# A change to a kernel

A Trainium2 kernel in raw Bass. Each change is traced through the code before it is run; then its result is given, and at the end why.

## The inputs

From the reference program:

~~~python
D_MODEL = 1024
BATCH = 1
SEQ = 256
DEPTH = 2
N_MIXERS = 2
N_CONV_LAYERS = (DEPTH + 1) // 2
N_ATTN_LAYERS = DEPTH // 2
D_FF = 2816
CONV_WIDTH = 3
HEAD_DIM = 64
N_Q_HEADS = D_MODEL // HEAD_DIM
N_KV_HEADS = 4
GROUP = N_Q_HEADS // N_KV_HEADS
WINDOW = 128
BLOCK = 128
ROPE_THETA = 10000.0
RMS_EPS = 1e-6
kernel_name = "hybrid_shortconv_swa_sink_macaron"
_drawn_inputs = setup_inputs
def setup_inputs(seed: int = 0) -> dict:
    key = jax.random.key(seed)
    ks = jax.random.split(key, 20)
    D, F = D_MODEL, D_FF
    qkv_w = (N_Q_HEADS + 2 * N_KV_HEADS) * HEAD_DIM
    def nrm(k, shape, fan_in):
        return jax.random.normal(k, shape, jnp.float32) * (fan_in ** -0.5)
    def gain(k, shape):
        return 1.0 + 0.05 * jax.random.normal(k, shape, jnp.float32)
    x = jax.random.normal(ks[0], (BATCH, SEQ, D), jnp.float32)
    positions = jnp.broadcast_to(jnp.arange(SEQ, dtype=jnp.int32)[None, :], (BATCH, SEQ))
    return {
        "x": x,
        "positions": positions,
        "ln_ff1": gain(ks[1], (DEPTH, D)),
        "w_ff1_in": nrm(ks[2], (DEPTH, D, 2 * F), D),
        "w_ff1_out": nrm(ks[3], (DEPTH, F, D), F),
        "ln_mix": gain(ks[4], (DEPTH, D)),
        "ln_ff2": gain(ks[5], (DEPTH, D)),
        "w_ff2_in": nrm(ks[6], (DEPTH, D, 2 * F), D),
        "w_ff2_out": nrm(ks[7], (DEPTH, F, D), F),
        "conv_w_in": nrm(ks[8], (N_CONV_LAYERS, D, 3 * D), D),
        "conv_kernel": nrm(ks[9], (N_CONV_LAYERS, CONV_WIDTH, D), CONV_WIDTH),
        "conv_w_out": nrm(ks[10], (N_CONV_LAYERS, D, D), D),
        "attn_w_qkv": nrm(ks[11], (N_ATTN_LAYERS, D, qkv_w), D),
        "attn_sinks": 0.5 * jax.random.normal(ks[12], (N_ATTN_LAYERS, N_Q_HEADS), jnp.float32),
        "attn_w_o": nrm(ks[13], (N_ATTN_LAYERS, N_Q_HEADS * HEAD_DIM, D), N_Q_HEADS * HEAD_DIM),
        "ln_final": gain(ks[14], (D,)),
    }
def setup_inputs(seed=0):
    import zlib
    import numpy as np
    out = dict(_drawn_inputs(seed))
    spreads = {}
    factors = {'attn_sinks': 8.0}
    for name, (base, spread) in spreads.items():
        noise = np.random.default_rng([zlib.crc32(name.encode()), seed]).standard_normal(out[name].shape)
        drawn = base * np.exp(spread * noise) if base else spread * noise
        out[name] = __import__('jax').numpy.asarray(drawn.astype(out[name].dtype))
    for name, factor in factors.items():
        out[name] = (out[name] * factor).astype(out[name].dtype)
    return out
~~~

## The kernel

This version passes the check below. Parts that the changes do not touch are left out, as marked.

~~~python
from contextlib import ExitStack
import math
import numpy as np
import concourse.bass as bass
from concourse import mybir
F32 = mybir.dt.float32
F32R = mybir.dt.float32r
I32 = mybir.dt.int32
ALU = mybir.AluOpType
ACT = mybir.ActivationFunctionType
AX = mybir.AxisListType
P = 128
D = 1024
SEQ = 256
NT = SEQ // P
KD = D // P
F = 2816
UNIT = 256
NJ = F // UNIT
W = 512
HALF = KD // 2
HD = 64
NKV = 4
NQ = 16
EPS = 1e-6
THETA = 10000.0
NEG = -3.4028234663852886e38
FF, CONV, ATTN = "ff", "conv", "attn"
STAGES = [FF, CONV, FF, FF, ATTN, FF]
IN_UNITS = {FF: NJ, CONV: 3 * D // W, ATTN: (NQ + 2 * NKV) * HD // W}
OUT_UNITS = {FF: NJ, CONV: D // UNIT, ATTN: D // UNIT}
IN_BASE = [sum(IN_UNITS[k] for k in STAGES[:s]) for s in range(len(STAGES) + 1)]
OUT_BASE = [sum(OUT_UNITS[k] for k in STAGES[:s]) for s in range(len(STAGES) + 1)]
FF_INDEX = {0: 0, 2: 1, 3: 2, 5: 3}
WARM_UP = 18
PIECES = 4
LOOP_FROM, LOOP_TURNS = 2, 4
Q = 32
CONV_COLS = [D, 2 * D, D + W, 2 * D + W, 0, W]
ATTN_COLS = [NQ * HD, 0, W]
GAIN_ROWS = len(STAGES) * KD
CONV_ROWS = 3 * KD
def two_pi_parts(count, bits):
    parts, rest = [], 2 * math.pi
    for _ in range(count - 1):
        _, e = math.frexp(rest)
# ... lines 47 to 51 left out
def attention_group(g):
    chunk, r = divmod(g, 6)
    if r < 2:
        return 0, list(range(8 * chunk + r, 8 * chunk + 8, 2))
    first = 8 * chunk + (0, 1, 4, 5)[r - 2]
    return 1, [first, first + 2]
GROUPS = 12
BATCH_LAST = [1, 5, 7, 11]
def exps_through(g):
    return sum(len(attention_group(n)[1]) for n in range(g + 1))
def late_out_at(n, kt):
    return 4 * (n - 2) + 2 * kt
def rope_writes(n):
    return 4 * n if n <= 2 else 8 + 2 * (n - 2)
def build(nc, x_in, positions, ln_ff1, w_ff1_in, w_ff1_out, ln_mix, ln_ff2, w_ff2_in, w_ff2_out,
# ... lines 67 to 70 left out
    gains = [ln_ff1, ln_mix, ln_ff2]
    with ExitStack() as ctx:
        def sb(name, shape, dt=F32):
            return ctx.enter_context(nc.sbuf_tensor(name, shape, dt))
        def sem(name):
            return ctx.enter_context(nc.semaphore(name))
        raw_in = sb("raw_in", [P, KD, W])
        raw_out = sb("raw_out", [P, 2, D])
        in_hi = sb("in_hi", [P, 2, KD, W], F32R)
        in_lo = sb("in_lo", [P, 2, KD, W], F32R)
# ... lines 81 to 83 left out
        xT_hi = sb("xT_hi", [P, KD, SEQ], F32R)
        xT_lo = sb("xT_lo", [P, KD, SEQ], F32R)
# ... lines 86 to 91 left out
        scratch = sb("scratch", [P, 6656])
        ident = sb("ident", [P, P])
        band = sb("band", [P, 2 * P])
        rows = sb("rows", [GAIN_ROWS + CONV_ROWS, P])
        cols = sb("cols", [P, GAIN_ROWS + CONV_ROWS])
# ... lines 97 to 108 left out
        minus_half = sb("minus_half", [P, 1])
        warm = sb("warm", [P, 1])
# ... lines 111 to 123 left out
        PAD = SEQ + 2
        z_feat = scratch[:, 2048:2048 + KD * PAD].rearrange("p (k n) -> p k n", k=KD)
# ... lines 126 to 132 left out
        kT = scratch[:, 4608:5632].rearrange("p (h n) -> p h n", h=NKV)
        pT = scratch[:, 5632:6656].rearrange("p (s n) -> p s n", s=2)
        hT_f = scratch[:, 6144:6656].rearrange("p (k n) -> p k n", k=2)
        g_fin = scratch[:, 0:D]
        fin = scratch[:, D:3 * D].rearrange("p (t n) -> p t n", t=NT)
        acc = [[ctx.enter_context(nc.psum_tensor(f"acc{t}{h}", [P, W], F32)) for h in range(2)] for t in range(NT)]
        proj = [ctx.enter_context(nc.psum_tensor(f"proj{t}", [P, W], F32)) for t in range(NT)]
        tp = [ctx.enter_context(nc.psum_tensor(f"tp{i}", [P, W], F32)) for i in range(2)]
        tp4 = [b[:, :].rearrange("p (k n) -> p k n", k=HALF) for b in tp]
        scores = [acc[0], proj]
        pT_ps = [acc[1][0], tp[0]]
        o_ps = [acc[1][1], tp[1]]
        oT_ps = [0, 1, 0, 0]
        x_landed = [sem(f"x_landed{t}") for t in range(NT)]
        rows_landed = sem("rows_landed")
        pos_landed = sem("pos_landed")
        g_fin_landed = sem("g_fin_landed")
        in_landed = [sem(f"in_landed{q}") for q in range(PIECES)]
        out_landed = [sem(f"out_landed{h}") for h in range(2)]
# ... lines 152 to 155 left out
        proj_done = sem("proj_done")
# ... lines 157 to 160 left out
        xT_ps = sem("xT_ps")
        gained = sem("gained")
        xT_hi_done = sem("xT_hi_done")
        xT_lo_done = sem("xT_lo_done")
# ... lines 165 to 174 left out
        consts_ready = sem("consts_ready")
        cols_ps = sem("cols_ps")
        cols_ready = sem("cols_ready")
# ... lines 178 to 180 left out
        pads_ready = sem("pads_ready")
# ... lines 182 to 210 left out
        stored = sem("stored")
        def gain_of(m, half):
            layer, which = divmod(m, 3)
            at = (2 * which + layer) * KD + half * HALF
            return cols[:, at:at + HALF].unsqueeze(2).to_broadcast([P, HALF, P])
        block = ctx.enter_context(nc.Block())
        @block.sync
        def _(sp):
            def load_in(u, s, col, up=None, pieces=range(PIECES)):
                src = w_in[s].rearrange("(k p) n -> p k n", p=P)
                for q in pieces:
                    if not isinstance(u, int) or u >= 1:
                        sp.wait_ge(in_lo_done, PIECES * (u - 1) + q + 1)
                    ks = slice(2 * q, 2 * q + 2)
                    if up is None:
                        sp.dma_start(raw_in[:, ks, :], src[:, ks, bass.ds(col, W)]).then_inc(in_landed[q], 32)
                    else:
                        for n, at in enumerate((col, up)):
                            sp.dma_start(raw_in[:, ks, n * UNIT:(n + 1) * UNIT],
                                         src[:, ks, bass.ds(at, UNIT)]).then_inc(in_landed[q], 16)
            def load_out(o, s, row):
                for h in range(2):
                    if not isinstance(o, int) or o >= 1:
                        sp.wait_ge(out_lo_done, 2 * (o - 1) + h + 1)
                    sp.dma_start(raw_out[:, h, :], w_out[s][bass.ds(row + h * P, P), :]).then_inc(out_landed[h], 16)
            def first_in(s):
                if s == len(STAGES):
                    return
                col = {FF: 0, CONV: CONV_COLS[0], ATTN: ATTN_COLS[0]}[STAGES[s]]
                load_in(IN_BASE[s], s, col, F if STAGES[s] == FF else None)
            sp.dma_start(x[:, 0, :], x_in[0, 0:P, :]).then_inc(x_landed[0], 16)
            load_in(0, 0, 0, F, (0, 1))
            sp.dma_start(x[:, 1, :], x_in[0, P:2 * P, :]).then_inc(x_landed[1], 16)
            load_in(0, 0, 0, F, (2, 3))
            load_in(1, 0, UNIT, F + UNIT)
            sp.dma_start(sink[:, :], attn_sinks[0].partition_broadcast(P)).then_inc(pos_landed, 16)
            sp.dma_start(freq[:, :], inv_freq).then_inc(pos_landed, 16)
            with nc.allow_non_contiguous_dma(reason="256 positions, four bytes each"):
                sp.dma_start(pos_i[:, :], positions[0].rearrange("(t p) -> p t", p=P)).then_inc(pos_landed, 16)
            for s, kind in enumerate(STAGES):
                u, o = IN_BASE[s], OUT_BASE[s]
                if kind == FF:
                    if s > 0:
                        load_in(u + 1, s, UNIT, F + UNIT)
                    load_out(o, s, 0)
                    with sp.Fori(1, NJ - 1) as j:
                        load_in(u + 1 + j, s, (j + 1) * UNIT, (j + 1) * UNIT + F)
                        load_out(o + j, s, j * UNIT)
                    first_in(s + 1)
# ... lines 260 to 287 left out
        def _(pool):
            pool.memset(ident[:, :], 0.0).then_inc(ident_ready, 1)
            pool.wait_ge(ident_ready, 1)
            pool.affine_select(out=ident[:, :], in_=ident[:, :], compare_op=ALU.not_equal, fill=1.0, base=0,
                               pattern=[[-1, P]], channel_multiplier=1).then_inc(ident_ready, 1)
            pool.memset(minus_half[:, :], -0.5).then_inc(consts_ready, 1)
            pool.memset(band[:, :], 0.0).then_inc(consts_ready, 1)
            pool.wait_ge(consts_ready, 2)
            pool.affine_select(out=band[:, :], in_=band[:, :], compare_op=ALU.is_ge, fill=NEG, base=-1,
                               pattern=[[1, 2 * P]], channel_multiplier=-1).then_inc(consts_ready, 1)
            pool.wait_ge(consts_ready, 3)
            pool.affine_select(out=band[:, :], in_=band[:, :], compare_op=ALU.is_ge, fill=NEG, base=P,
                               pattern=[[-1, 2 * P]], channel_multiplier=1).then_inc(consts_ready, 1)
            pool.memset(z_feat[:, :, 0:2], 0.0).then_inc(pads_ready, 1)
            def rope_sums(n):
                heads = NKV if n < 2 else 8
                a = rope_cos[:, 0:heads * HD].rearrange("p (h e d) -> p h e d", h=heads, e=2)
                b = rope_sin[:, 0:heads * HD].rearrange("p (h e d) -> p h e d", h=heads, e=2)
                pool.wait_ge(rope_ab, n + 1)
                if n >= 4:
                    pool.wait_ge(qk_ps, n - 1)
                if n < 2:
                    dst = kd_tok[:, n, :].rearrange("p (h c e d) -> p c h e d", h=heads, c=2, e=2)
                    dsts = [dst[:, 0], dst[:, 1]]
                else:
                    dsts = [q_tok[:, n % 2, :].rearrange("p (h e d) -> p h e d", h=heads, e=2)]
                for to in dsts:
                    pool.tensor_tensor(to[:, :, 0, :], a[:, :, 0, :], b[:, :, 1, :], ALU.subtract).then_inc(rope_out, 1)
                    pool.tensor_tensor(to[:, :, 1, :], a[:, :, 1, :], b[:, :, 0, :], ALU.add).then_inc(rope_out, 1)
            for m in range(len(STAGES) + 1):
                for t in range(NT):
                    i = 2 * m + t
                    pool.wait_ge(sq_ready, i + 1)
                    pool.tensor_scalar(mean_sq[:, i:i + 1], sq_sum[:, i:i + 1], 1.0 / D, EPS,
                                       ALU.mult, ALU.add).then_inc(mean_ready, 1)
                    pool.wait_ge(mean_ready, i + 1)
                    pool.tensor_tensor(rstd[:, i:i + 1], mean_sq[:, i:i + 1], minus_half[:, :],
                                       ALU.pow).then_inc(rstd_ready, 1)
                if m < len(STAGES) and STAGES[m] == ATTN:
                    for n in range(6):
                        rope_sums(n)
        @block.scalar
        def _(act):
            def split_in(u, slot, pieces):
                for q in pieces:
                    act.wait_ge(in_landed[q], 32 * (u + 1))
                    if q == 0 and (not isinstance(u, int) or u >= 2):
                        act.wait_ge(proj_done, 2 * (u - 1))
                    act.activation(in_hi[:, slot, 2 * q:2 * q + 2, :], raw_in[:, 2 * q:2 * q + 2, :],
                                   ACT.Copy).then_inc(in_hi_done, 1)
            def split_out(o, slot, halves=(0, 1)):
                for h in halves:
                    act.wait_ge(out_landed[h], 16 * (o + 1))
                    if h == 0 and (not isinstance(o, int) or o >= 2):
                        act.wait_ge(out_used, o - 1)
                    act.activation(out_hi[:, slot, h, :], raw_out[:, h, :], ACT.Copy).then_inc(out_hi_done, 1)
            def split_late_out(s, n, halves=(0, 1)):
                slot = (IN_BASE[s + 1] - 1) % 2
                for h in halves:
                    act.wait_ge(out_landed[h], 16 * (OUT_BASE[s] + n + 1))
                    if h == 0:
                        act.wait_ge(proj_done, 2 * IN_BASE[s + 1])
                    k = late_out_at(n, h)
                    act.activation(in_hi[:, slot, k:k + 2, :],
                                   raw_out[:, h, :].rearrange("p (k n) -> p k n", k=2), ACT.Copy).then_inc(out_hi_done, 1)
            def norm_hi(m, t):
                for half in range(2):
                    act.wait_ge(gained, 4 * m + 2 * t + half + 1)
                    act.activation(xT_hi[:, half * HALF:(half + 1) * HALF, t * P:(t + 1) * P],
                                   pair[:, half, :].rearrange("p (k n) -> p k n", k=HALF),
                                   ACT.Copy).then_inc(xT_hi_done, 1)
            def squares(m, t):
                if m == 0:
                    act.wait_ge(x_landed[t], 16)
                else:
                    act.wait_ge(x_ready, 4 * (m - 1) + 2 * t + 2)
                i = 2 * m + t
                if i >= 1:
                    act.wait_ge(sq_ready, i)
                act.activation(gated[:, :], x[:, t, :], ACT.Square, accum_out=sq_sum[:, i:i + 1]).then_inc(sq_ready, 1)
            def silu(c, u, t, first_of=None):
                act.wait_ge(proj_done, 2 * u + t + 1)
                if first_of is not None:
                    act.wait_ge(rstd_ready, 2 * first_of + t + 1)
                    act.wait_ge(sq_ready, 2 * first_of + 2)
                act.activation(silu_buf[:, t, :], proj[t][:, 0:UNIT], ACT.Silu,
                               scale=rstd_col[0][:, t:t + 1]).then_inc(silu_done, 1)
            def hidden_hi(f, j, slot):
                act.wait_ge(hT_moved, (NJ - 1) * f + j + 1)
                act.activation(hT_hi[:, slot, :, :], hT_f[:, :, :], ACT.Copy).then_inc(hT_hi_done, 1)
            def last_hidden_hi(f, slot):
                act.wait_ge(hT_ps, f + 1)
                act.activation(hT_hi[:, slot, :, :].rearrange("p k n -> p (k n)"), tp[0][:, :],
                               ACT.Copy).then_inc(hT_hi_done, 1)
            for n, g in enumerate(gains):
                act.dma_start(rows[n * 2 * KD:(n + 1) * 2 * KD, :],
                              g.rearrange("l (k p) -> (l k) p", p=P)).then_inc(rows_landed, 16)
            act.dma_start(rows[GAIN_ROWS:GAIN_ROWS + CONV_ROWS, :],
                          conv_kernel[0].rearrange("w (k p) -> (w k) p", p=P)).then_inc(rows_landed, 16)
            rstd_col = [None]
            split_in(0, 0, (0,))
            norm_hi(0, 0)
            split_in(0, 0, (1, 2, 3))
            norm_hi(0, 1)
            squares(0, 0)
            squares(0, 1)
            for s, kind in enumerate(STAGES):
                u, o, m = IN_BASE[s], OUT_BASE[s], s
                rstd_col[0] = rstd[:, 2 * m:2 * m + 2]
                next_u = IN_BASE[s + 1] if s + 1 < len(STAGES) else None
                if kind == FF:
                    f, c = FF_INDEX[s], NJ * FF_INDEX[s]
                    if s > 0 and STAGES[s - 1] != FF:
                        act.wait_ge(out_used, o)
                    split_in(u + 1, (u + 1) % 2, (0, 1))
                    silu(c, u, 0, m)
                    split_in(u + 1, (u + 1) % 2, (2, 3))
                    silu(c, u, 1, m)
                    split_out(o, o % 2)
                    if s == 3:
# ... lines 408 to 410 left out
                    def middle(j, par):
                        silu(c + j, u + j, 0)
                        hidden_hi(f, j - 1, (c + par + 1) % 2)
                        split_in(u + j + 1, (u + par + 1) % 2, (0, 1, 2))
                        silu(c + j, u + j, 1)
                        split_in(u + j + 1, (u + par + 1) % 2, (3,))
                        split_out(o + j, (o + par) % 2)
# ... lines 418 to 442 left out
                    def z_to_features(half, t):
                        act.wait_ge(z_ps, 2 * half + t + 1)
                        act.activation(z_feat[:, half * HALF:(half + 1) * HALF, 2 + t * P:2 + (t + 1) * P],
                                       tp4[t], ACT.Copy).then_inc(z_feat_ready, 1)
                    def y_hi_conv(half, t):
                        act.wait_ge(y_f_ready, 2 * half + t + 1)
                        act.activation(y_hi[:, half * HALF:(half + 1) * HALF, t * P:(t + 1) * P],
                                       pair[:, t, :].rearrange("p (k n) -> p k n", k=HALF),
                                       ACT.Copy).then_inc(y_hi_done, 1)
                    def unit(q, pieces):
                        split_in(u + q, (u + q) % 2, pieces)
# ... lines 454 to 482 left out
                    def v_rows(t):
                        act.wait_ge(proj_done, 2 * u + t + 1)
                        act.wait_ge(rstd_ready, 2 * m + t + 1)
                        act.activation(v_tok[:, t, :], proj[t][:, 256:512], ACT.Copy,
                                       scale=rstd_col[0][:, t:t + 1]).then_inc(v_ready, 1)
                    def qk_out(n):
                        act.wait_ge(qk_ps, n + 1)
                        t = n % 2
                        to = kT[:, :, t * P:(t + 1) * P] if n < 2 else \
                            qT[:, HALF * (n // 2 - 1):HALF * (n // 2), t * P:(t + 1) * P]
                        act.activation(to, tp4[t], ACT.Copy).then_inc(qkT_ready, 1)
# ... lines 494 to 501 left out
                    def sink_exps(b):
                        half, t = divmod(b, 2)
                        hs = slice(8 * half, 8 * half + 8)
                        act.wait_ge(sink_arg_ready, b + 1)
                        act.activation(sink_exp[:, t, hs], sink_arg[:, t, hs], ACT.Exp).then_inc(sink_exp_done, 1)
                    def probs_out(g):
                        act.wait_ge(probT_ps, g + 1)
                        if g >= 2:
                            act.wait_ge(pv_done, g - 1)
                        act.activation(pT[:, g % 2, :], pT_ps[g // 6][:, :], ACT.Copy).then_inc(probT_ready, 1)
                    def y_hi_attn(b):
                        act.wait_ge(o_ps_T, b + 1)
                        half, t = divmod(b, 2)
                        act.activation(y_hi[:, half * HALF:(half + 1) * HALF, t * P:(t + 1) * P],
                                       tp4[oT_ps[b]], ACT.Copy).then_inc(y_hi_done, 1)
                    def next_piece(q):
                        split_in(next_u, next_u % 2, (q,))
# ... lines 519 to 578 left out
        def _(dve):
            steps = [0]
            def step(instruction):
                instruction.then_inc(vec_step, 1)
                steps[0] += 1
                dve.wait_ge(vec_step, steps[0])
            def split_in(u, slot, pieces):
                for q in pieces:
                    dve.wait_ge(in_hi_done, PIECES * u + q + 1)
                    dve.tensor_tensor(in_lo[:, slot, 2 * q:2 * q + 2, :], raw_in[:, 2 * q:2 * q + 2, :],
                                      in_hi[:, slot, 2 * q:2 * q + 2, :].bitcast(F32),
                                      ALU.subtract).then_inc(in_lo_done, 1)
            def split_out(o, slot, halves=(0, 1)):
                for h in halves:
                    dve.wait_ge(out_hi_done, 2 * o + h + 1)
                    dve.tensor_tensor(out_lo[:, slot, h, :], raw_out[:, h, :], out_hi[:, slot, h, :].bitcast(F32),
                                      ALU.subtract).then_inc(out_lo_done, 1)
            def split_late_out(s, n, halves=(0, 1)):
                slot = (IN_BASE[s + 1] - 1) % 2
# ... lines 598 to 615 left out
            def norm_lo(m, t):
                norm_gain(m, t)
                norm_rest(m, t)
            def norm_gain(m, t):
                for half in range(2):
                    n = 4 * m + 2 * t + half
                    dve.wait_ge(xT_ps, n + 1)
                    if n >= 2:
                        dve.wait_ge(xT_lo_done, n - 1)
                    dve.tensor_tensor(pair[:, half, :].rearrange("p (k n) -> p k n", k=HALF), tp4[half],
                                      gain_of(m, half), ALU.mult).then_inc(gained, 1)
            def norm_rest(m, t):
                for half in range(2):
                    n = 4 * m + 2 * t + half
                    ks, ts = slice(half * HALF, (half + 1) * HALF), slice(t * P, (t + 1) * P)
                    dve.wait_ge(xT_hi_done, n + 1)
                    dve.tensor_tensor(xT_lo[:, ks, ts], pair[:, half, :].rearrange("p (k n) -> p k n", k=HALF),
                                      xT_hi[:, ks, ts].bitcast(F32), ALU.subtract).then_inc(xT_lo_done, 1)
            def hidden(c, t, after=None):
                dve.wait_ge(silu_done, 2 * c + t + 1)
                if after is not None:
                    dve.wait_ge(*after)
                dve.scalar_tensor_tensor(out=hid_buf[:, t, :], in0=proj[t][:, UNIT:2 * UNIT],
                                         scalar=rstd_col[0][:, t:t + 1], in1=silu_buf[:, t, :],
                                         op0=ALU.mult, op1=ALU.mult).then_inc(h_ready, 1)
            def move_hidden(c):
                dve.wait_ge(h_ready, 2 * c + 2)
                for b in range(P // Q):
                    for a in range(P // Q):
                        last = dve.transpose(
                            hT_f[a * Q:(a + 1) * Q, :, :].rearrange("p k (t n) -> p k t n", t=NT)[:, :, :, b * Q:(b + 1) * Q],
                            hid_buf[b * Q:(b + 1) * Q, :, :].rearrange("p t (k n) -> p k t n", k=2)[:, :, :, a * Q:(a + 1) * Q])
                last.then_inc(hT_moved, 1)
            def hidden_lo(c, slot):
                dve.wait_ge(hT_hi_done, c + 1)
                dve.tensor_tensor(hT_lo[:, slot, :, :], hT_f[:, :, :],
                                  hT_hi[:, slot, :, :].bitcast(F32), ALU.subtract).then_inc(hT_lo_done, 1)
            def last_hidden_lo(c, slot):
                dve.wait_ge(hT_hi_done, c + 1)
                dve.tensor_tensor(hT_lo[:, slot, :, :].rearrange("p k n -> p (k n)"), tp[0][:, :],
                                  hT_hi[:, slot, :, :].rearrange("p k n -> p (k n)").bitcast(F32),
                                  ALU.subtract).then_inc(hT_lo_done, 1)
            def rope_angles():
# ... lines 659 to 670 left out
                step(dve.scalar_tensor_tensor(out=turns[:, :, :], in0=angle[:, :, :], scalar=-1.0,
                                              in1=angle[:, :, :], op0=ALU.mult, op1=ALU.max))
                dve.tensor_scalar(turns[:, :, :], turns[:, :, :], -1.0, math.pi / 2, ALU.mult, ALU.add).then_inc(trig_arg, 1)
                dve.tensor_scalar(neg_sink[:, :], sink[:, :], -1.0, None, ALU.mult).then_inc(vec_step, 1)
                steps[0] += 1
            rstd_col = [None]
            dve.wait_ge(cols_ps, 1)
            dve.tensor_copy(cols[:, :], proj[1][:, 0:GAIN_ROWS + CONV_ROWS]).then_inc(cols_ready, 1)
            dve.wait_ge(cols_ready, 1)
            norm_gain(0, 0)
            split_in(0, 0, (0,))
            norm_rest(0, 0)
            split_in(0, 0, (1, 2, 3))
            norm_lo(0, 1)
            for s, kind in enumerate(STAGES):
                u, o, m = IN_BASE[s], OUT_BASE[s], s
                rstd_col[0] = rstd[:, 2 * m:2 * m + 2]
                next_u = IN_BASE[s + 1] if s + 1 < len(STAGES) else None
                if kind == FF:
                    f, c = FF_INDEX[s], NJ * FF_INDEX[s]
                    split_in(u + 1, (u + 1) % 2, (0, 1))
                    hidden(c, 0, (hT_ps, f) if f else None)
                    split_in(u + 1, (u + 1) % 2, (2, 3))
                    hidden(c, 1)
                    move_hidden(c)
                    split_out(o, o % 2)
                    def middle(j, par):
                        hidden(c + j, 0, (hT_moved, (NJ - 1) * f + j))
                        hidden_lo(c + j - 1, (c + par + 1) % 2)
                        split_in(u + j + 1, (u + par + 1) % 2, (0, 1, 2))
                        hidden(c + j, 1)
                        split_in(u + j + 1, (u + par + 1) % 2, (3,))
                        move_hidden(c + j)
                        split_out(o + j, (o + par) % 2)
# ... lines 705 to 752 left out
                    def y_lo_conv(half, t):
                        ks, ts = slice(half * HALF, (half + 1) * HALF), slice(t * P, (t + 1) * P)
                        dve.wait_ge(y_hi_done, 2 * half + t + 1)
                        dve.tensor_tensor(y_lo[:, ks, ts], pair[:, t, :].rearrange("p (k n) -> p k n", k=HALF),
                                          y_hi[:, ks, ts].bitcast(F32), ALU.subtract).then_inc(y_lo_done, 1)
                    def unit(q, pieces):
                        split_in(u + q, (u + q) % 2, pieces)
# ... lines 760 to 817 left out
                    def sink_args(b):
                        half, t = divmod(b, 2)
                        hs = slice(8 * half, 8 * half + 8)
                        dve.wait_ge(neg_max_ready, BATCH_LAST[b] + 1)
                        dve.tensor_tensor(sink_arg[:, t, hs], neg_max[:, t, hs], neg_sink[:, hs],
                                          ALU.subtract).then_inc(sink_arg_ready, 1)
# ... lines 824 to 841 left out
                    def y_lo_attn(b):
                        half, t = divmod(b, 2)
                        ks, ts = slice(half * HALF, (half + 1) * HALF), slice(t * P, (t + 1) * P)
                        dve.wait_ge(y_hi_done, 4 + b + 1)
                        dve.tensor_tensor(y_lo[:, ks, ts], tp4[oT_ps[b]], y_hi[:, ks, ts].bitcast(F32),
                                          ALU.subtract).then_inc(y_lo_done, 1)
# ... lines 848 to 853 left out
                    def next_piece(q):
                        split_in(next_u, next_u % 2, (q,))
# ... lines 856 to 912 left out
        def _(pe):
            def project(m, u, t, slot, ks=range(KD), first=False, fresh=False):
                if 0 in ks and not first and not fresh:
                    pe.wait_ge(in_lo_done, PIECES * (u + 1))
                for k in ks:
                    if first and k % HALF == 0:
                        pe.wait_ge(xT_lo_done, 4 * m + 2 * t + k // HALF + 1)
                    if (fresh or first and t == 0) and k % 2 == 0:
                        pe.wait_ge(in_lo_done, PIECES * u + k // 2 + 1)
                    x_hi, x_lo = (a[:, k, t * P:(t + 1) * P] for a in (xT_hi, xT_lo))
                    pe.matmul(proj[t][:, :], x_hi, in_hi[:, slot, k, :], start=(k == 0), stop=False)
                    pe.matmul(proj[t][:, :], x_hi, in_lo[:, slot, k, :], start=False, stop=False)
                    last = pe.matmul(proj[t][:, :], x_lo, in_hi[:, slot, k, :], start=False, stop=(k == KD - 1))
                if KD - 1 in ks:
                    last.then_inc(proj_done, 1)
# ... lines 928 to 939 left out
            def down_hidden(c, o, t, h_slot, slot, parts=range(6), start=False, stop=False, halves=(0, 1)):
                for part in parts:
                    kt, n = divmod(part, 3)
                    last = down(*(a[:, h_slot, kt, t * P:(t + 1) * P] for a in (hT_hi, hT_lo)), t, slot, kt,
                                start=(start and kt == 0), stop=(stop and kt == 1), passes=(n,), halves=halves)
                return last
# ... lines 946 to 954 left out
            def transpose_x(m, t):
                for half in range(2):
                    if m == 0:
                        pe.wait_ge(x_landed[t], 16)
                    else:
                        pe.wait_ge(x_ready, 4 * (m - 1) + 2 * t + half + 1)
                    if t == 1:
                        pe.wait_ge(gained, 4 * m + half + 1)
                    for n in range(HALF):
                        k = half * HALF + n
                        last = pe.transpose(tp[half][:, n * P:(n + 1) * P], x[:, t, k * P:(k + 1) * P], ident[:, :])
                    last.then_inc(xT_ps, 1)
            def transpose_hidden(c):
                pe.wait_ge(h_ready, 2 * c + 2)
                for kt in range(2):
                    for t in range(NT):
                        last = pe.transpose(tp[0][:, kt * SEQ + t * P:kt * SEQ + (t + 1) * P],
                                            hid_buf[:, t, kt * P:(kt + 1) * P], ident[:, :])
                last.then_inc(hT_ps, 1)
            def transpose_rows(rows_of, bank, done):
                for n in range(HALF):
                    last = pe.transpose(tp[bank][:, n * P:(n + 1) * P], rows_of[:, n * P:(n + 1) * P], ident[:, :])
                last.then_inc(done, 1)
            pe.wait_ge(ident_ready, 2)
            transpose_x(0, 0)
            pe.wait_ge(rows_landed, 16 * (len(gains) + 1))
            n_rows = GAIN_ROWS + CONV_ROWS
            pe.transpose(proj[1][:, 0:n_rows], rows[:, :], ident[0:n_rows, 0:n_rows]).then_inc(cols_ps, 1)
            for _ in range(WARM_UP):
                pe.transpose(acc[0][0][:, 0:P], ident[:, :], ident[:, :])
            for s, kind in enumerate(STAGES):
                u, o, m = IN_BASE[s], OUT_BASE[s], s
                last_stage = s + 1 == len(STAGES)
                project(m, u, 0, u % 2, range(0, HALF), first=True)
                transpose_x(m, 1)
                project(m, u, 0, u % 2, range(HALF, KD), first=True)
                project(m, u, 1, u % 2, first=True)
                if kind == FF:
                    c = NJ * FF_INDEX[s]
                    def middle(j, par, start=False):
                        for t in range(NT):
                            pe.wait_ge(h_ready, 2 * (c + j - 1) + t + 1)
                            project(m, u + j, t, (u + par) % 2, fresh=(start and t == 0))
                        pe.wait_ge(hT_lo_done, c + j)
                        pe.wait_ge(out_lo_done, 2 * (o + j))
                        for t in range(NT):
                            last = down_hidden(c + j - 1, o + j - 1, t, (c + par + 1) % 2, (o + par + 1) % 2, start=start)
                        last.then_inc(out_used, 1)
                    middle(1, 1, start=True)
                    with pe.Fori(0, LOOP_TURNS) as i:
                        for b in range(2):
                            middle(LOOP_FROM + 2 * i + b, b)
# ... lines 1007 to 1030 left out
                    def unit(q, t, *free):
                        for semaphore, count in free:
                            pe.wait_ge(semaphore, count)
                        project(m, u + q, t, (u + q) % 2, fresh=(q == 1 and t == 0))
                    def transpose_z(half, t):
                        pe.wait_ge(z_ready, 2 * half + t + 1)
                        if half == 1:
                            pe.wait_ge(z_feat_ready, t + 1)
                        transpose_rows(z_tok[:, t, :], t, z_ps)
                    def transpose_b(half, t):
                        pe.wait_ge(c_ready, 4 + 2 * half + t + 1)
                        if half == 0:
                            pe.wait_ge(z_feat_ready, 2 + t + 1)
                        else:
                            pe.wait_ge(y_f_ready, t + 1)
                        transpose_rows(c_tok[:, t, :], t, b_ps)
# ... lines 1047 to 1063 left out
                    def queries(n, t, ks=range(KD)):
                        if 0 in ks:
                            pe.wait_ge(rope_ab, 2 * (n - 1) + t + 1)
                            if n == 1:
                                pe.wait_ge(v_ready, t + 1)
                        project(m, u + n, t, (u + n) % 2, ks, fresh=(n == 1 and t == 0))
                    def transpose_qk(n):
                        pe.wait_ge(rope_out, rope_writes(n + 1))
                        if n >= 2:
                            pe.wait_ge(qkT_ready, n - 1)
                        if n >= 4:
                            pe.wait_ge(y_lo_done, 4 + 1)
                        transpose_rows((kd_tok if n < 2 else q_tok)[:, n % 2, :], n % 2, qk_ps)
# ... lines 1077 to 1186 left out
_INS = ["x", "positions", "ln_ff1", "w_ff1_in", "w_ff1_out", "ln_mix", "ln_ff2", "w_ff2_in", "w_ff2_out",
        "conv_w_in", "conv_kernel", "conv_w_out", "attn_w_qkv", "attn_sinks", "attn_w_o", "ln_final"]
def kernel(**inputs):
# ... lines 1190 to 1196 left out
    for name, a in given.items():
        arrays[f"in_{name}"] = a
        args.append(nc.dram_tensor(f"in_{name}", a.shape, mybir.dt.from_np(a.dtype), kind="ExternalInput").ap())
    args.append(nc.dram_tensor("out_0", (1, SEQ, D), F32, kind="ExternalOutput").ap())
# ... lines 1201 to 1204 left out
~~~

## The check

Each version is built for the chip and then run in the instruction-level simulator with its race detector on. The run must end, and the outputs must be finite and agree with the reference within bounds. A version can fail by a data race, a semaphore race, a deadlock, NaN or inf, wrong values, a read of memory that it has not written, or a refusal by the build. The simulator fills memory that was never written with NaN and refuses most reads of bytes that still belong to an earlier tile. The race detector takes semaphore waits and drains, with what follows from them, as order. Queue order serves between TensorE's matmuls and transposes, except in the row-tile case below; on another engine it does not order a compute instruction's write after an earlier compute instruction's read, whatever the distance. It also counts as data races, when nothing orders them, two engines on one PSUM bank and 32-partition quadrant, reads included; two matmuls from different row tiles of one tiling mode into one bank and quadrant; and two Pool instructions in which different Q7 cores both read or both write the same 16 partitions, the cores being counted from each operand's start partition. A wait on an engine's compute instruction covers its earlier compute instructions. Most reads of SBUF or PSUM bytes last written under another tensor's name are refused, padding included.

## Change 1, to the kernel above

~~~diff
--- before.py
+++ after.py
@@ -32,7 +32,7 @@
 IN_BASE = [sum(IN_UNITS[k] for k in STAGES[:s]) for s in range(len(STAGES) + 1)]
 OUT_BASE = [sum(OUT_UNITS[k] for k in STAGES[:s]) for s in range(len(STAGES) + 1)]
 FF_INDEX = {0: 0, 2: 1, 3: 2, 5: 3}
-WARM_UP = 18
+WARM_UP = 7
 PIECES = 4
 LOOP_FROM, LOOP_TURNS = 2, 4
 Q = 32
@@ -133,6 +133,9 @@
         kT = scratch[:, 4608:5632].rearrange("p (h n) -> p h n", h=NKV)
         pT = scratch[:, 5632:6656].rearrange("p (s n) -> p s n", s=2)
         hT_f = scratch[:, 6144:6656].rearrange("p (k n) -> p k n", k=2)
+        raw_next = scratch[:, 0:KD * W].rearrange("p (k n) -> p k n", k=KD)
+        x0g = scratch[:, 4096:5120].rearrange("p (k n) -> p k n", k=KD)
+        warm_src = scratch[:, 5120:5248]
         g_fin = scratch[:, 0:D]
         fin = scratch[:, D:3 * D].rearrange("p (t n) -> p t n", t=NT)
         acc = [[ctx.enter_context(nc.psum_tensor(f"acc{t}{h}", [P, W], F32)) for h in range(2)] for t in range(NT)]
@@ -144,7 +147,13 @@
         o_ps = [acc[1][1], tp[1]]
         oT_ps = [0, 1, 0, 0]
         x_landed = [sem(f"x_landed{t}") for t in range(NT)]
+        first_rows_landed = sem("first_rows_landed")
         rows_landed = sem("rows_landed")
+        first_landed = [sem(f"first_landed{q}") for q in range(PIECES)]
+        warm_ready = sem("warm_ready")
+        x0g_ready = sem("x0g_ready")
+        x0_hi_done = sem("x0_hi_done")
+        x0_lo_done = sem("x0_lo_done")
         pos_landed = sem("pos_landed")
         g_fin_landed = sem("g_fin_landed")
         in_landed = [sem(f"in_landed{q}") for q in range(PIECES)]
@@ -216,18 +225,18 @@
         block = ctx.enter_context(nc.Block())
         @block.sync
         def _(sp):
-            def load_in(u, s, col, up=None, pieces=range(PIECES)):
+            def load_in(u, s, col, up=None, pieces=range(PIECES), to=raw_in, free=True, landed=in_landed):
                 src = w_in[s].rearrange("(k p) n -> p k n", p=P)
                 for q in pieces:
-                    if not isinstance(u, int) or u >= 1:
+                    if free:
                         sp.wait_ge(in_lo_done, PIECES * (u - 1) + q + 1)
                     ks = slice(2 * q, 2 * q + 2)
                     if up is None:
                         sp.dma_start(raw_in[:, ks, :], src[:, ks, bass.ds(col, W)]).then_inc(in_landed[q], 32)
                     else:
                         for n, at in enumerate((col, up)):
-                            sp.dma_start(raw_in[:, ks, n * UNIT:(n + 1) * UNIT],
-                                         src[:, ks, bass.ds(at, UNIT)]).then_inc(in_landed[q], 16)
+                            sp.dma_start(to[:, ks, n * UNIT:(n + 1) * UNIT],
+                                         src[:, ks, bass.ds(at, UNIT)]).then_inc(landed[q], 16)
             def load_out(o, s, row):
                 for h in range(2):
                     if not isinstance(o, int) or o >= 1:
@@ -239,10 +248,10 @@
                 col = {FF: 0, CONV: CONV_COLS[0], ATTN: ATTN_COLS[0]}[STAGES[s]]
                 load_in(IN_BASE[s], s, col, F if STAGES[s] == FF else None)
             sp.dma_start(x[:, 0, :], x_in[0, 0:P, :]).then_inc(x_landed[0], 16)
-            load_in(0, 0, 0, F, (0, 1))
+            load_in(0, 0, 0, F, (0, 1), free=False, landed=first_landed)
             sp.dma_start(x[:, 1, :], x_in[0, P:2 * P, :]).then_inc(x_landed[1], 16)
-            load_in(0, 0, 0, F, (2, 3))
-            load_in(1, 0, UNIT, F + UNIT)
+            load_in(0, 0, 0, F, (2, 3), free=False, landed=first_landed)
+            load_in(1, 0, UNIT, F + UNIT, to=raw_next, free=False)
             sp.dma_start(sink[:, :], attn_sinks[0].partition_broadcast(P)).then_inc(pos_landed, 16)
             sp.dma_start(freq[:, :], inv_freq).then_inc(pos_landed, 16)
             with nc.allow_non_contiguous_dma(reason="256 positions, four bytes each"):
@@ -253,6 +262,8 @@
                     if s > 0:
                         load_in(u + 1, s, UNIT, F + UNIT)
                     load_out(o, s, 0)
+                    if s == 0:
+                        sp.wait_ge(proj_done, 1)
                     with sp.Fori(1, NJ - 1) as j:
                         load_in(u + 1 + j, s, (j + 1) * UNIT, (j + 1) * UNIT + F)
                         load_out(o + j, s, j * UNIT)
@@ -298,7 +309,6 @@
             pool.wait_ge(consts_ready, 3)
             pool.affine_select(out=band[:, :], in_=band[:, :], compare_op=ALU.is_ge, fill=NEG, base=P,
                                pattern=[[-1, 2 * P]], channel_multiplier=1).then_inc(consts_ready, 1)
-            pool.memset(z_feat[:, :, 0:2], 0.0).then_inc(pads_ready, 1)
             def rope_sums(n):
                 heads = NKV if n < 2 else 8
                 a = rope_cos[:, 0:heads * HD].rearrange("p (h e d) -> p h e d", h=heads, e=2)
@@ -323,17 +333,22 @@
                     pool.wait_ge(mean_ready, i + 1)
                     pool.tensor_tensor(rstd[:, i:i + 1], mean_sq[:, i:i + 1], minus_half[:, :],
                                        ALU.pow).then_inc(rstd_ready, 1)
+                if m < len(STAGES) and STAGES[m] == CONV:
+                    pool.memset(z_feat[:, :, 0:2], 0.0).then_inc(pads_ready, 1)
                 if m < len(STAGES) and STAGES[m] == ATTN:
                     for n in range(6):
                         rope_sums(n)
         @block.scalar
         def _(act):
-            def split_in(u, slot, pieces):
+            def split_in(u, slot, pieces, raw=raw_in):
                 for q in pieces:
-                    act.wait_ge(in_landed[q], 32 * (u + 1))
+                    if isinstance(u, int) and u == 0:
+                        act.wait_ge(first_landed[q], 32)
+                    else:
+                        act.wait_ge(in_landed[q], 32 * u)
                     if q == 0 and (not isinstance(u, int) or u >= 2):
                         act.wait_ge(proj_done, 2 * (u - 1))
-                    act.activation(in_hi[:, slot, 2 * q:2 * q + 2, :], raw_in[:, 2 * q:2 * q + 2, :],
+                    act.activation(in_hi[:, slot, 2 * q:2 * q + 2, :], raw[:, 2 * q:2 * q + 2, :],
                                    ACT.Copy).then_inc(in_hi_done, 1)
             def split_out(o, slot, halves=(0, 1)):
                 for h in halves:
@@ -352,7 +367,7 @@
                                    raw_out[:, h, :].rearrange("p (k n) -> p k n", k=2), ACT.Copy).then_inc(out_hi_done, 1)
             def norm_hi(m, t):
                 for half in range(2):
-                    act.wait_ge(gained, 4 * m + 2 * t + half + 1)
+                    act.wait_ge(gained, 4 * m + 2 * t + half - 1)
                     act.activation(xT_hi[:, half * HALF:(half + 1) * HALF, t * P:(t + 1) * P],
                                    pair[:, half, :].rearrange("p (k n) -> p k n", k=HALF),
                                    ACT.Copy).then_inc(xT_hi_done, 1)
@@ -379,18 +394,25 @@
                 act.wait_ge(hT_ps, f + 1)
                 act.activation(hT_hi[:, slot, :, :].rearrange("p k n -> p (k n)"), tp[0][:, :],
                                ACT.Copy).then_inc(hT_hi_done, 1)
+            def first_hi(half):
+                act.wait_ge(x0g_ready, half + 1)
+                ks = slice(half * HALF, (half + 1) * HALF)
+                act.activation(xT_hi[:, ks, 0:P], x0g[:, ks, :], ACT.Copy).then_inc(x0_hi_done, 1)
             for n, g in enumerate(gains):
                 act.dma_start(rows[n * 2 * KD:(n + 1) * 2 * KD, :],
-                              g.rearrange("l (k p) -> (l k) p", p=P)).then_inc(rows_landed, 16)
+                              g.rearrange("l (k p) -> (l k) p", p=P)).then_inc(rows_landed if n else first_rows_landed, 16)
             act.dma_start(rows[GAIN_ROWS:GAIN_ROWS + CONV_ROWS, :],
                           conv_kernel[0].rearrange("w (k p) -> (w k) p", p=P)).then_inc(rows_landed, 16)
             rstd_col = [None]
-            split_in(0, 0, (0,))
-            norm_hi(0, 0)
-            split_in(0, 0, (1, 2, 3))
+            act.wait_ge(consts_ready, 1)
+            act.activation(warm[:, :], minus_half[:, :], ACT.Silu)
+            split_in(0, 0, (0, 1))
+            squares(0, 0)
             norm_hi(0, 1)
-            squares(0, 0)
+            split_in(0, 0, (2, 3))
             squares(0, 1)
+            for half in range(2):
+                first_hi(half)
             for s, kind in enumerate(STAGES):
                 u, o, m = IN_BASE[s], OUT_BASE[s], s
                 rstd_col[0] = rstd[:, 2 * m:2 * m + 2]
@@ -399,9 +421,10 @@
                     f, c = FF_INDEX[s], NJ * FF_INDEX[s]
                     if s > 0 and STAGES[s - 1] != FF:
                         act.wait_ge(out_used, o)
-                    split_in(u + 1, (u + 1) % 2, (0, 1))
+                    raw = raw_in if s > 0 else raw_next
+                    split_in(u + 1, (u + 1) % 2, (0, 1), raw)
                     silu(c, u, 0, m)
-                    split_in(u + 1, (u + 1) % 2, (2, 3))
+                    split_in(u + 1, (u + 1) % 2, (2, 3), raw)
                     silu(c, u, 1, m)
                     split_out(o, o % 2)
                     if s == 3:
@@ -582,10 +605,10 @@
                 instruction.then_inc(vec_step, 1)
                 steps[0] += 1
                 dve.wait_ge(vec_step, steps[0])
-            def split_in(u, slot, pieces):
+            def split_in(u, slot, pieces, raw=raw_in):
                 for q in pieces:
                     dve.wait_ge(in_hi_done, PIECES * u + q + 1)
-                    dve.tensor_tensor(in_lo[:, slot, 2 * q:2 * q + 2, :], raw_in[:, 2 * q:2 * q + 2, :],
+                    dve.tensor_tensor(in_lo[:, slot, 2 * q:2 * q + 2, :], raw[:, 2 * q:2 * q + 2, :],
                                       in_hi[:, slot, 2 * q:2 * q + 2, :].bitcast(F32),
                                       ALU.subtract).then_inc(in_lo_done, 1)
             def split_out(o, slot, halves=(0, 1)):
@@ -620,15 +643,15 @@
                 for half in range(2):
                     n = 4 * m + 2 * t + half
                     dve.wait_ge(xT_ps, n + 1)
-                    if n >= 2:
-                        dve.wait_ge(xT_lo_done, n - 1)
+                    if n >= 4:
+                        dve.wait_ge(xT_lo_done, n - 3)
                     dve.tensor_tensor(pair[:, half, :].rearrange("p (k n) -> p k n", k=HALF), tp4[half],
                                       gain_of(m, half), ALU.mult).then_inc(gained, 1)
             def norm_rest(m, t):
                 for half in range(2):
                     n = 4 * m + 2 * t + half
                     ks, ts = slice(half * HALF, (half + 1) * HALF), slice(t * P, (t + 1) * P)
-                    dve.wait_ge(xT_hi_done, n + 1)
+                    dve.wait_ge(xT_hi_done, n - 1)
                     dve.tensor_tensor(xT_lo[:, ks, ts], pair[:, half, :].rearrange("p (k n) -> p k n", k=HALF),
                                       xT_hi[:, ks, ts].bitcast(F32), ALU.subtract).then_inc(xT_lo_done, 1)
             def hidden(c, t, after=None):
@@ -674,23 +697,39 @@
                 dve.tensor_scalar(neg_sink[:, :], sink[:, :], -1.0, None, ALU.mult).then_inc(vec_step, 1)
                 steps[0] += 1
             rstd_col = [None]
+            def first_gain(half):
+                dve.wait_ge(xT_ps, half + 1)
+                ks = slice(half * HALF, (half + 1) * HALF)
+                dve.tensor_tensor(x0g[:, ks, :], tp4[half], gain_of(0, half), ALU.mult).then_inc(x0g_ready, 1)
+            def first_lo(half):
+                dve.wait_ge(x0_hi_done, half + 1)
+                ks = slice(half * HALF, (half + 1) * HALF)
+                dve.tensor_tensor(xT_lo[:, ks, 0:P], x0g[:, ks, :], xT_hi[:, ks, 0:P].bitcast(F32),
+                                  ALU.subtract).then_inc(x0_lo_done, 1)
+            dve.memset(warm_src, 1.0).then_inc(warm_ready, 1)
             dve.wait_ge(cols_ps, 1)
-            dve.tensor_copy(cols[:, :], proj[1][:, 0:GAIN_ROWS + CONV_ROWS]).then_inc(cols_ready, 1)
+            dve.tensor_copy(cols[:, 0:2 * KD], proj[1][:, 0:2 * KD]).then_inc(cols_ready, 1)
             dve.wait_ge(cols_ready, 1)
-            norm_gain(0, 0)
-            split_in(0, 0, (0,))
-            norm_rest(0, 0)
-            split_in(0, 0, (1, 2, 3))
+            first_gain(0)
+            first_gain(1)
+            dve.wait_ge(cols_ps, 2)
+            dve.tensor_copy(cols[:, 2 * KD:], proj[1][:, 2 * KD:GAIN_ROWS + CONV_ROWS]).then_inc(cols_ready, 1)
+            dve.wait_ge(cols_ready, 2)
+            split_in(0, 0, (0, 1))
             norm_lo(0, 1)
+            split_in(0, 0, (2, 3))
+            for half in range(2):
+                first_lo(half)
             for s, kind in enumerate(STAGES):
                 u, o, m = IN_BASE[s], OUT_BASE[s], s
                 rstd_col[0] = rstd[:, 2 * m:2 * m + 2]
                 next_u = IN_BASE[s + 1] if s + 1 < len(STAGES) else None
                 if kind == FF:
                     f, c = FF_INDEX[s], NJ * FF_INDEX[s]
-                    split_in(u + 1, (u + 1) % 2, (0, 1))
+                    raw = raw_in if s > 0 else raw_next
+                    split_in(u + 1, (u + 1) % 2, (0, 1), raw)
                     hidden(c, 0, (hT_ps, f) if f else None)
-                    split_in(u + 1, (u + 1) % 2, (2, 3))
+                    split_in(u + 1, (u + 1) % 2, (2, 3), raw)
                     hidden(c, 1)
                     move_hidden(c)
                     split_out(o, o % 2)
@@ -916,8 +955,8 @@
                     pe.wait_ge(in_lo_done, PIECES * (u + 1))
                 for k in ks:
                     if first and k % HALF == 0:
-                        pe.wait_ge(xT_lo_done, 4 * m + 2 * t + k // HALF + 1)
-                    if (fresh or first and t == 0) and k % 2 == 0:
+                        pe.wait_ge(xT_lo_done, 4 * m + 2 * t + k // HALF - 1)
+                    if (fresh or first and (t == 0 or m == 0)) and k % 2 == 0:
                         pe.wait_ge(in_lo_done, PIECES * u + k // 2 + 1)
                     x_hi, x_lo = (a[:, k, t * P:(t + 1) * P] for a in (xT_hi, xT_lo))
                     pe.matmul(proj[t][:, :], x_hi, in_hi[:, slot, k, :], start=(k == 0), stop=False)
@@ -958,8 +997,10 @@
                         pe.wait_ge(x_landed[t], 16)
                     else:
                         pe.wait_ge(x_ready, 4 * (m - 1) + 2 * t + half + 1)
-                    if t == 1:
-                        pe.wait_ge(gained, 4 * m + half + 1)
+                    if t == 1 and m == 0:
+                        pe.wait_ge(x0g_ready, half + 1)
+                    elif t == 1:
+                        pe.wait_ge(gained, 4 * m + half - 1)
                     for n in range(HALF):
                         k = half * HALF + n
                         last = pe.transpose(tp[half][:, n * P:(n + 1) * P], x[:, t, k * P:(k + 1) * P], ident[:, :])
@@ -975,19 +1016,40 @@
                 for n in range(HALF):
                     last = pe.transpose(tp[bank][:, n * P:(n + 1) * P], rows_of[:, n * P:(n + 1) * P], ident[:, :])
                 last.then_inc(done, 1)
+            def project_whole(ks):
+                for k in ks:
+                    if k % HALF == 0:
+                        pe.wait_ge(x0g_ready, k // HALF + 1)
+                    if k % 2 == 0:
+                        pe.wait_ge(first_landed[k // 2], 32)
+                    last = pe.matmul(proj[0][:, :], x0g[:, k, :], raw_in[:, k, :], start=(k == 0), stop=(k == KD - 1))
+                if KD - 1 in ks:
+                    last.then_inc(proj_done, 1)
+            def transpose_cols(n_rows):
+                pe.transpose(proj[1][:, 0:n_rows], rows[0:n_rows, :], ident[0:n_rows, 0:n_rows]).then_inc(cols_ps, 1)
+            pe.wait_ge(warm_ready, 1)
+            for _ in range(WARM_UP):
+                pe.matmul(acc[0][0][:, 0:P], warm_src, warm_src, start=True, stop=True)
             pe.wait_ge(ident_ready, 2)
+            pe.wait_ge(first_rows_landed, 16)
+            transpose_cols(2 * KD)
             transpose_x(0, 0)
-            pe.wait_ge(rows_landed, 16 * (len(gains) + 1))
-            n_rows = GAIN_ROWS + CONV_ROWS
-            pe.transpose(proj[1][:, 0:n_rows], rows[:, :], ident[0:n_rows, 0:n_rows]).then_inc(cols_ps, 1)
-            for _ in range(WARM_UP):
-                pe.transpose(acc[0][0][:, 0:P], ident[:, :], ident[:, :])
+            project_whole(range(0, 1))
+            pe.wait_ge(rows_landed, 16 * len(gains))
+            pe.wait_ge(cols_ready, 1)
+            transpose_cols(GAIN_ROWS + CONV_ROWS)
             for s, kind in enumerate(STAGES):
                 u, o, m = IN_BASE[s], OUT_BASE[s], s
                 last_stage = s + 1 == len(STAGES)
-                project(m, u, 0, u % 2, range(0, HALF), first=True)
+                if s == 0:
+                    project_whole(range(1, HALF))
+                else:
+                    project(m, u, 0, u % 2, range(0, HALF), first=True)
                 transpose_x(m, 1)
-                project(m, u, 0, u % 2, range(HALF, KD), first=True)
+                if s == 0:
+                    project_whole(range(HALF, KD))
+                else:
+                    project(m, u, 0, u % 2, range(HALF, KD), first=True)
                 project(m, u, 1, u % 2, first=True)
                 if kind == FF:
                     c = NJ * FF_INDEX[s]
@@ -1000,6 +1062,8 @@
                         for t in range(NT):
                             last = down_hidden(c + j - 1, o + j - 1, t, (c + par + 1) % 2, (o + par + 1) % 2, start=start)
                         last.then_inc(out_used, 1)
+                    if s == 0:
+                        pe.wait_ge(x0_lo_done, 2)
                     middle(1, 1, start=True)
                     with pe.Fori(0, LOOP_TURNS) as i:
                         for b in range(2):
~~~

### Trace

**Step 1. The hunks in order.**
- `WARM_UP` goes from 18 to 7.
- New views of `scratch`: `raw_next` (columns 0–4095), `x0g` (4096–5119), `warm_src` (5120–5247).
- Nine new semaphores: `first_rows_landed`, `first_landed` ×4, `warm_ready`, `x0g_ready`, `x0_hi_done`, `x0_lo_done`.
- SP: unit 0 lands on `first_landed`, unit 1 lands in `raw_next`, and a `proj_done` wait precedes the first stage's loop.
- Pool: the `z_feat` pad memset moves behind stage 1's rstd.
- ACT: `in_landed` thresholds become `32 * u`, `gained` thresholds drop by 2, a warm Silu and `first_hi` are added, the prologue is reordered.
- DVE: `xT_lo_done` and `xT_hi_done` thresholds drop by 2; `first_gain`, `first_lo`, a split `cols` copy and the `warm_src` memset are added.
- PE: `project_whole` takes fp32 `x0g` by `raw_in` into `proj[0]`; columns are transposed twice into `proj[1]`; warm matmuls write `acc[0][0]`.

**Step 2. Do the landing counts match?** Unit 0 gives each `first_landed[q]` two DMAs of 16, so 32, and ACT and PE wait for 32. Unit 1 brings `in_landed[q]` to 32, and ACT waits `32 * 1`. Unit 2 brings it to 64; conv and attention units add 32 in one DMA; a middle unit 6 waits 192. Could unit 2's increments meet unit 1's wait? `sp.wait_ge(in_lo_done, PIECES * (u - 1) + q + 1)` demands 5+q for unit 2, which follows ACT's unit 1 split. The skill's DMA page warns about two in-flight DMAs sharing a semaphore; here only the full total of both is awaited. Nothing wrong in the counts.

**Step 3. Is `raw_in` overwritten while PE still reads it?** `project_whole` reads pieces 0–3 directly. Unit 2 is the next writer, and `sp.wait_ge(proj_done, 1)` stands ahead of the Fori. That increment sits on the k=7 matmul, the last reader on PE. ACT's and DVE's unit 0 reads precede `in_lo_done` 5. The overwrite is ordered.

**Step 4. Shifted norm counters.** `gained`, `xT_hi_done` and `xT_lo_done` lose the two increments of (m=0, t=0).
- m=0, t=1: `norm_hi` waits `gained` 1, 2; `norm_rest` waits `xT_hi_done` 1, 2; `project` waits `xT_lo_done` 1, 2.
- m=1, t=0: n=4 waits `xT_lo_done` 1, the read of `pair[:, 0]` for n=2. `norm_hi` waits `gained` 3, which is that write.
- m=5, t=1: `norm_hi` waits 21 and 22, and 2+4·5 = 22 is the total.
- `transpose_x(1, 1)` waits `gained` 3, 4, the m=1, t=0 reads of `tp`.

For n=2, 3 no wait remains, yet `pair` has no earlier user, since `first_gain` writes `x0g`. `xT_ps` still counts four per m. All printed users shift alike.

**Step 5. Does the prologue deadlock?** PE waits `warm_ready` (DVE's first instruction), the identity and `first_rows_landed` 16, then makes `cols_ps` 1. DVE copies 16 columns and raises `cols_ready` 1. PE's `transpose_x(0, 0)` gives `xT_ps` 2, DVE raises `x0g_ready` to 2, and PE does k=0. PE waits `rows_landed` 48: two gains and the conv kernel give 3·16. `cols_ps` becomes 2 and DVE copies columns 16–71.

DVE next wants `in_hi_done` 1, 2, which ACT gives after its table warm-up. DVE then wants `xT_ps` 3, 4: PE runs k=1–3, then `transpose_x(0, 1)` with `x0g_ready` 1, 2, needing nothing more of DVE. `gained` 1, 2 release ACT's `norm_hi`, DVE finishes, ACT splits pieces 2, 3, then come `first_hi` and `first_lo`. PE's k=4–7 need only landings and `x0g`. Its t=1 projection waits `xT_lo_done` and `in_lo_done` 1 to 4, all produced by then. Every wait has an earlier producer.

**Step 6. PSUM banks.** Could the second `transpose_cols` collide with DVE's first copy in `proj[1]`? `pe.wait_ge(cols_ready, 1)` closes that. Could `project(..., 1)` start while DVE makes its second copy? It waits `xT_lo_done` 1, on a DVE instruction queued after that copy; a wait covers earlier ones, and DVE itself waited `cols_ready` 2. `tp[half]` is rewritten only after `x0g_ready`. The open group in `proj[0]` spans transposes into other banks, and the skill's PSUM page limits the `first_mm` clear to the output's bank, so k=0's sum survives. `acc[0][0]` is touched only by PE here, and `middle(1, 1, start=True)` starts it afresh.

**Step 7. Operands and values.** `x0g[:, k, :]` is [128, 128] and `raw_in[:, k, :]` [128, 512], both fp32, filling one bank. Gains stand at columns 0–7 for m=0, inside the first 16 copied. The full fp32 product replaces the three-pass split, and `silu` and `hidden` still apply rstd by token. `warm_src` is memset before PE reads it; ACT waits `consts_ready` 1, the `minus_half` memset, before the Silu. No value is lost.

**Step 8. First use of `xT` columns 0–127 by later units.** `first_hi` and `first_lo` fill both halves. PE waits `x0_lo_done` 2 before `middle(1, 1)`. DVE's wait on `x0_hi_done` carries ACT's writes along, so both tensors are covered.

**Step 9. `raw_next` and its reuse.** Unit 1 goes through `split_in(..., raw)` on ACT and DVE, and `middle` returns to `raw_in` with unit 2, matching the loads. Slot 1 is fresh. Unit 2 in slot 0 waits `proj_done` 2, after t=1's reads.

The pads at 2048+258k lie inside `raw_next`; row 7 ends at 4112, reaching into `x0g`. Could the moved memset hit live data? Pool first waits `sq_ready` 4 for m=1; ACT's `squares(1, 1)` waits `x_ready`, which depends on stage 0's finished output. ACT's splits are earlier on its queue; PE's and DVE's reads lie upstream. The memset still precedes `pads_ready`, and its columns 0–1 of each row are disjoint from `z_to_features`' writes from column 2.

**Step 10. What is not visible.** The placement of `silu_buf`, `hid_buf` and `gated` is in left-out lines; if any lay in scratch 0–5247, stage 0 would clobber `raw_next` or `x0g`. The printed views put only `hT_f` (6144 up) there for FF, and no overlap is shown. Left-out `residual` and `taps` waits are likewise unseen.

**Step 11. Weighing.** No printed line yields a fault. The riskiest new access is PE's direct fp32 read of `raw_in` against the reload for unit 2, closed by `sp.wait_ge(proj_done, 1)`; next is the pad memset over `raw_next`, closed by `pool.wait_ge(sq_ready, i + 1)`. The forecast is that this version will pass, with the residual doubt in the unseen scratch layout.

Verdict before the run: it passes the check (chance of passing: 84 in 100).

### Result

The version passed the check. It also gave the right result on a Trainium2 chip.

## Why change 1 passed

A near version failed with a semaphore race:

~~~text
SemaphoreRace: SP (I-62) increments semaphore 110:in_landed0 from 32 to 48 and is not ordered after Activation (I-762)'s wait for it >= 32, which can be met by SP (I-53) (incremented it to 16), SP (I-54) (incremented it to 32) and also by SP (I-54) (incremented it to 32) and this update: on hardware the wait may pass after either.
~~~

From that version to this one:

~~~diff
--- before.py
+++ after.py
@@ -150,4 +150,5 @@
         first_rows_landed = sem("first_rows_landed")
         rows_landed = sem("rows_landed")
+        first_landed = [sem(f"first_landed{q}") for q in range(PIECES)]
         warm_ready = sem("warm_ready")
         x0g_ready = sem("x0g_ready")
@@ -225,5 +226,5 @@
         @block.sync
         def _(sp):
-            def load_in(u, s, col, up=None, pieces=range(PIECES), to=raw_in, free=True):
+            def load_in(u, s, col, up=None, pieces=range(PIECES), to=raw_in, free=True, landed=in_landed):
                 src = w_in[s].rearrange("(k p) n -> p k n", p=P)
                 for q in pieces:
@@ -236,5 +237,5 @@
                         for n, at in enumerate((col, up)):
                             sp.dma_start(to[:, ks, n * UNIT:(n + 1) * UNIT],
-                                         src[:, ks, bass.ds(at, UNIT)]).then_inc(in_landed[q], 16)
+                                         src[:, ks, bass.ds(at, UNIT)]).then_inc(landed[q], 16)
             def load_out(o, s, row):
                 for h in range(2):
@@ -248,7 +249,7 @@
                 load_in(IN_BASE[s], s, col, F if STAGES[s] == FF else None)
             sp.dma_start(x[:, 0, :], x_in[0, 0:P, :]).then_inc(x_landed[0], 16)
-            load_in(0, 0, 0, F, (0, 1), free=False)
+            load_in(0, 0, 0, F, (0, 1), free=False, landed=first_landed)
             sp.dma_start(x[:, 1, :], x_in[0, P:2 * P, :]).then_inc(x_landed[1], 16)
-            load_in(0, 0, 0, F, (2, 3), free=False)
+            load_in(0, 0, 0, F, (2, 3), free=False, landed=first_landed)
             load_in(1, 0, UNIT, F + UNIT, to=raw_next, free=False)
             sp.dma_start(sink[:, :], attn_sinks[0].partition_broadcast(P)).then_inc(pos_landed, 16)
@@ -342,5 +343,8 @@
             def split_in(u, slot, pieces, raw=raw_in):
                 for q in pieces:
-                    act.wait_ge(in_landed[q], 32 * (u + 1))
+                    if isinstance(u, int) and u == 0:
+                        act.wait_ge(first_landed[q], 32)
+                    else:
+                        act.wait_ge(in_landed[q], 32 * u)
                     if q == 0 and (not isinstance(u, int) or u >= 2):
                         act.wait_ge(proj_done, 2 * (u - 1))
@@ -1018,5 +1022,5 @@
                         pe.wait_ge(x0g_ready, k // HALF + 1)
                     if k % 2 == 0:
-                        pe.wait_ge(in_landed[k // 2], 32)
+                        pe.wait_ge(first_landed[k // 2], 32)
                     last = pe.matmul(proj[0][:, :], x0g[:, k, :], raw_in[:, k, :], start=(k == 0), stop=(k == KD - 1))
                 if KD - 1 in ks:
~~~

Unit 1 now loads into `raw_next` with `free=False`, so its DMAs are issued without waiting for unit 0 to be consumed. The place that could most easily break is the landing semaphore.

In the near version both units counted on `in_landed[q]`. Unit 0's two DMAs take it to 16 and 32, and unit 1's next DMA, SP (I-62), takes it from 32 to 48 while Activation (I-762) may still be waiting for 32. The message says that wait can be met by I-53 and I-54, or by I-54 and this update. The rule comes from the message. The DMA page gives the hardware ground: engine increments of a later DMA can fill the count of an earlier one.

Here `load_in(0, 0, 0, F, (0, 1), free=False, landed=first_landed)`, with its twin for pieces 2 and 3, gives unit 0 its own semaphores. Both `act.wait_ge(first_landed[q], 32)` and PE's `pe.wait_ge(first_landed[k // 2], 32)` wait for the full total of two DMAs, and nothing increments further. Unit 1 alone brings `in_landed[q]` to 32. Unit 2's increments come behind `in_lo_done` 5 to 8, after ACT's unit 1 split, so `act.wait_ge(in_landed[q], 32 * u)` meets one set of increments.

The trace in hindsight. The forecast was right. Step 2 decided it: unit 0 ends at 32 on `first_landed`, unit 1 at 32 on `in_landed`, unit 2 behind `in_lo_done` 5+q. It tested unit 2 against unit 1, and treated the unit 0 against unit 1 case only by noting separate semaphores.

The counts of step 4 hold on a recount: `gained` totals 22, and `transpose_x(1, 1)` waits for 3 and 4.

Step 10 rested on left-out lines for `silu_buf`, `hid_buf` and `gated`. The pass settles that no overlap harmed this run, and the same for the unseen `residual` and `taps` waits.

To carry over. When a load is issued earlier into a second buffer, check whether its increments can reach a semaphore on which the previous load's wait is still open; where that wait does not count the later DMA's increment, a shared landing count is safe only if that increment is ordered after that wait or after the increments that the wait counts.
